# A change to a kernel

A Trainium2 kernel in raw Bass. Each change is traced through the code before it is run; then its result is given, and at the end why.

## The inputs

From the reference program:

~~~python
D_MODEL = 1024
BATCH = 1
SEQ = 512
DEPTH = 4
DEC_BATCH = 8
DEC_SEQ = 1
PAST_LEN = 1024
PAGE_SIZE = 128
N_MIXERS = 3
N_NSA = (DEPTH + 2) // 3
N_GDN = (DEPTH + 1) // 3
N_LRU = DEPTH // 3
NSA_DH = 64
NSA_HEADS = D_MODEL // NSA_DH
NSA_HPG = 4
NSA_KV = NSA_HEADS // NSA_HPG
NSA_Q = NSA_HEADS * NSA_DH
NSA_KVW = NSA_KV * NSA_DH
NSA_IN = NSA_Q + 6 * NSA_KVW + 3 * NSA_HEADS
ROT_DIM = NSA_DH // 4
ROPE_THETA = 500000.0
L_CMP = 32
L_SEL = 64
N_SEL = 16
WINDOW = 512
Q_BLOCK = 128
GDN_DK = 128
GDN_DV = 128
GDN_HEADS = D_MODEL // GDN_DV
GDN_QK = GDN_HEADS * GDN_DK
GDN_VW = GDN_HEADS * GDN_DV
GDN_CONV = 4
GDN_CONV_CH = 2 * GDN_QK + GDN_VW
GDN_IN = GDN_CONV_CH + GDN_VW + 2 * GDN_HEADS
GDN_CHUNK = 64
D_RNN = D_MODEL
LRU_BLOCKS = 8
LRU_BW = D_RNN // LRU_BLOCKS
LRU_CONV = 4
LRU_C = 8.0
D_FF = ((8 * D_MODEL // 3 + 127) // 128) * 128
FFN_CONV = 3
EPS = 1e-6
NEG = -1e30
FORCE = 1e4
kernel_name = 'nsa_gdn_rglru_hybrid_step'
~~~

The reference program's inputs, by name, type and shape:

~~~text
x_prompt: float32 [1, 512, 1024]
x_sample: float32 [8, 1, 1024]
cache_nsa_cmp: float32 [2, 80, 128, 2, 4, 64]
cache_nsa_sel: float32 [2, 80, 128, 2, 4, 64]
state_nsa_win: float32 [2, 8, 512, 2, 4, 64]
state_gdn_S: float32 [1, 8, 8, 128, 128]
state_gdn_conv: float32 [1, 8, 3, 3072]
state_lru_h: float32 [1, 8, 1024]
state_lru_conv: float32 [1, 8, 3, 1024]
state_ffn_conv: float32 [4, 8, 2, 5632]
page_table: int32 [8, 8]
norm_mix_g: float32 [4, 1024]
norm_ffn_g: float32 [4, 1024]
norm_final_g: float32 [1024]
nsa_w_in: float32 [2, 1024, 2608]
nsa_cmp_pe: float32 [2, 2, 32, 64]
nsa_cmp_w: float32 [2, 2, 32, 64, 64]
nsa_w_out: float32 [2, 1024, 1024]
gdn_w_in: float32 [1, 1024, 4112]
gdn_conv_w: float32 [1, 4, 3072]
gdn_A_log: float32 [1, 8]
gdn_dt_bias: float32 [1, 8]
gdn_norm_g: float32 [1, 128]
gdn_w_out: float32 [1, 1024, 1024]
lru_w_in: float32 [1, 1024, 2048]
lru_conv_w: float32 [1, 4, 1024]
lru_conv_b: float32 [1, 1024]
lru_w_ga: float32 [1, 8, 128, 128]
lru_b_ga: float32 [1, 1024]
lru_w_gx: float32 [1, 8, 128, 128]
lru_b_gx: float32 [1, 1024]
lru_lambda: float32 [1, 1024]
lru_w_out: float32 [1, 1024, 1024]
ffn_w_in: float32 [4, 1024, 5632]
ffn_conv_w: float32 [4, 3, 5632]
ffn_w_out: float32 [4, 2816, 1024]
~~~

## The kernel

This version passes the check below. Parts that the changes do not touch are left out, as marked.

~~~python
from contextlib import ExitStack
import concourse.bass as bass
from concourse import mybir
F32 = mybir.dt.float32
F32R = mybir.dt.float32r
BF16 = mybir.dt.bfloat16
I32 = mybir.dt.int32
ACT = mybir.ActivationFunctionType
ALU = mybir.AluOpType
AX = mybir.AxisListType.X
P = 128
D = 1024
KT = D // P
T = 512
B = 8
N = T + B
H = N // 2
# ... lines 18 to 21 left out
CH = 128
NCH = T // CH
HEADS = 16
# ... lines 25 to 27 left out
PCMP = T // 32
# ... lines 29 to 36 left out
class Steps:
    def __init__(self, eng, sem):
        self.eng, self.sem, self.n, self.at = eng, sem, 0, 0
# ... lines 40 to 42 left out
    def settle(self):
        self.eng.wait_ge(self.sem, self.at + self.n)
def flat(ap):
    return ap.rearrange("p o n -> p (o n)")
# ... lines 47 to 54 left out
    def sb(self, name, shape, dt=F32):
        return self.ctx.enter_context(self.nc.sbuf_tensor(f"{self.prefix}_{name}_sb", shape, dt))
# ... lines 57 to 60 left out
    def ps(self, name, shape, dt=F32):
# ... lines 62 to 65 left out
class Squares:
    def __init__(self, sc, g, ps, added):
        self.g, self.ps, self.added = g, ps, added
# ... lines 69 to 86 left out
    def pe(self, pe, ones, last):
        src = self.g.square[:, (KT - 1) % 2, :] if last else self.g.rstd[:, :]
# ... lines 89 to 103 left out
class Norm:
    def __init__(self, sc, g, gain, parts=None):
# ... lines 106 to 109 left out
        self.lo_done = sc.sem("x_lo_done")
# ... lines 111 to 122 left out
    def lead(self, act, kt):
        act.wait_ge(self.normed, kt + 1)
        act.activation(self.hi[:, kt, :], self.g.xn[:, kt, :], ACT.Copy).then_inc(self.hi_done, 1)
    def rest(self, dve, kt):
        dve.wait_ge(self.hi_done, kt + 1)
        dve.tensor_tensor(self.lo[:, kt, :], self.g.xn[:, kt, :], self.hi[:, kt, :], ALU.subtract).then_inc(self.lo_done, 1)
# ... lines 129 to 133 left out
class Weights:
    def __init__(self, sc, cols, raws, slots, place=None):
        self.raws, self.slots, self.cols = raws, slots, cols
# ... lines 137 to 144 left out
        self.lo_done = sc.sem("w_lo_done")
# ... lines 146 to 153 left out
    def load_pieces(self, sp, src):
        for c in range(4):
            for u in range(2):
                sp.dma_start(self.raw[:, u, c * 2 * P:(c + 1) * 2 * P],
                             src(u)[:, c * 2 * P:(c + 1) * 2 * P]).then_inc(self.piece_in[c], 16)
# ... lines 159 to 162 left out
    def rest_piece(self, pool, c):
        pool.wait_ge(*((self.hi_done, 2) if c == 3 else (self.piece_hi, c + 1)))
        ins = pool.tensor_tensor(self.piece(self.lo, c), self.piece(self.raw, c), self.piece(self.hi, c), ALU.subtract)
        ins.then_inc(*((self.lo_done, 2) if c == 3 else (self.piece_lo, 1)))
# ... lines 167 to 176 left out
    def project_first(self, pe, out, norm, projected):
        for kt in range(KT):
            if kt % 2 == 0:
                pe.wait_ge(*((self.lo_done, 2) if kt == 6 else (self.piece_lo, kt // 2 + 1)))
            pe.wait_ge(norm.lo_done, kt + 1)
            part = slice(kt * P, (kt + 1) * P)
# ... lines 183 to 187 left out
    def load(self, sp, u, src, cols=None, parts=None):
        if u >= self.raws:
            sp.wait_ge(self.lo_done, u - self.raws + 1)
# ... lines 191 to 193 left out
        sp.dma_start(raw, src).then_inc(self.raw_in[u % self.raws], 16)
    def lead(self, act, u):
        skipped = 1 if u % self.raws < self.early else 0
        act.wait_ge(self.raw_in[u % self.raws], 16 * (u // self.raws + 1 - skipped))
        act.activation(self.hi[:, u % self.slots], self.raw[:, u % self.raws], ACT.Copy).then_inc(self.hi_done, 1)
    def rest(self, eng, u):
        eng.wait_ge(self.hi_done, u + 1)
        eng.tensor_tensor(self.lo[:, u % self.slots], self.raw[:, u % self.raws], self.hi[:, u % self.slots],
                          ALU.subtract).then_inc(self.lo_done, 1)
    def project(self, pe, u, out, norm):
        pe.wait_ge(self.lo_done, u + 1)
        for kt in range(KT):
            part = slice(kt * P, (kt + 1) * P)
# ... lines 207 to 209 left out
def load_stage(nc, d, g):
    with ExitStack() as ctx:
        sc = Scope(nc, ctx, "load")
        other = sc.sb("other_half", [P, 2, P])
        ones = sc.sb("ones", [P, P])
        ps = sc.ps("ps", [P, 2, 512])
# ... lines 216 to 222 left out
        def _(sp):
            for c in range(4):
                sp.dma_start(g.xt[:, 2 * c:2 * c + 2], d["x_t"][:, 2 * c:2 * c + 2]).then_inc(x_in[c], 16)
            sp.dma_start(g.const[:], d["consts"]).then_inc(loaded, 16)
# ... lines 227 to 258 left out
def ffn_stage(nc, d, o, g, layer):
    groups = ((0, 12), (12, 10))
    with ExitStack() as ctx:
        sc = Scope(nc, ctx, f"ffn{layer}")
# ... lines 263 to 274 left out
        ps = sc.ps("ps", [P, 2, 2, 2, 512])
# ... lines 276 to 280 left out
        lo_done = sc.sem("lo_done")
# ... lines 282 to 286 left out
        joined = sc.sem("joined")
# ... lines 288 to 303 left out
        def pairs(eng, gi, pair):
            n = groups[gi][1]
            pair(0, True, False)
            with eng.Fori(1, n // 2 - 1) as i:
                pair(i, False, False)
            pair(n // 2 - 1, False, True)
# ... lines 310 to 312 left out
        def _(sp):
            def w_in_load(f, gi):
                s = f[1] % 2
                if not starts(f):
                    sp.wait_ge(lo_done, at(f, 1, 8 * gi - 1))
                src = d["ffn_w_in"][layer, bass.ds(at(f, 1, 0), 1)].rearrange("o p n -> p (o n)")
                sp.dma_start(raw[:, s], src).then_inc(raw_in[s], 16)
            for gi, (f0, n) in enumerate(groups):
                if gi:
                    w_in_load((0, f0), gi)
                else:
                    for c in range(4):
                        sp.dma_start(piece(raw[:, 0], c), piece(d["ffn_w_in"][layer, 0], c)).then_inc(piece_in[c], 16)
                w_in_load((0, f0 + 1), gi)
                if gi == 0:
                    sp.dma_start(conv_w[:], d["ffn_conv_w"][layer]).then_inc(small_in, 16)
                    sp.dma_start(state[:], d["ffn_state"][layer]).then_inc(small_in, 16)
                with sp.Fori(1, n // 2) as i:
                    w_in_load((i, f0), gi), w_in_load((i, f0 + 1), gi)
                for m in range(KT):
                    sp.wait_ge(lo_done, f0 + n + 8 * gi + m - 1)
                    sp.dma_start(raw[:, m % 2, 0:n * P], d["ffn_w_out"][layer, m, :, f0 * P:(f0 + n) * P]).then_inc(raw_in[m % 2], 16)
            sp.wait_ge(joined, FT)
            sp.dma_start(o["ffn_last"][layer], last[:]).then_inc(stored, 16)
            sp.dma_start(o["ffn_old"][layer], state[:, :, 1, :]).then_inc(stored, 16)
# ... lines 338 to 343 stand in the diff
            pool.wait_ge(kept, 16 * (2 * B // 4))
        @block.tensor
        def _(pe):
            def three(bank, w, xh, xl, start, stop):
                for k, (wp, xp) in enumerate(((w_hi, xh), (w_hi, xl), (w_lo, xh))):
                    for h in range(2):
                        mm = pe.matmul(psf[:, bank + h, 0:H], wp[:, w[0], w[1]:w[1] + P], xp[:, h * H:(h + 1) * H],
                                       start=start and k == 0, stop=stop and k == 2)
                return mm
            def first_tile():
                for kt in range(KT):
                    if kt % 2 == 0:
                        pe.wait_ge(*((lo_done, 1) if kt == 6 else (piece_lo, kt // 2 + 1)))
                    pe.wait_ge(norm.lo_done, kt + 1)
                    for vg in range(2):
                        mm = three(2 * vg, (0, (vg * KT + kt) * P), norm.hi[:, kt], norm.lo[:, kt], kt == 0, kt == KT - 1)
                        if kt == KT - 1:
                            mm.then_inc(projected, 1)
            def tile(f, gi):
# ... lines 363 to 365 left out
                pe.wait_ge(lo_done, at(f, 1, 8 * gi + 1))
# ... lines 367 to 373 left out
            for gi, (f0, n) in enumerate(groups):
# ... lines 375 to 377 left out
                for m in range(KT):
                    pe.wait_ge(lo_done, f0 + n + 8 * gi + m + 1)
                    if m == 0:
                        pe.wait_ge(copied, 2 * (f0 + n) - 2)
                        pe.wait_ge(joined, f0 + n - 2)
                    if m >= 3:
                        pe.wait_ge(added, KT * gi + m - 2)
                    for k in range(n):
                        if m == 0 and k >= n - 2:
                            pe.wait_ge(joined, f0 + k + 1)
# ... lines 388 to 393 left out
        def _(act):
            def split(gi, s, size, f=None, c=None):
# ... lines 396 to 398 left out
                act.activation(w_hi[:, s, 0:size], raw[:, s, 0:size], ACT.Copy).then_inc(hi_done, 1)
            norm.lead(act, 0)
            for c in range(4):
                act.wait_ge(piece_in[c], 16)
                ins = act.activation(piece(w_hi[:, 0], c), piece(raw[:, 0], c), ACT.Copy)
# ... lines 404 to 409 left out
            def copy(f):
                s = f[1] % 2
                for vg in range(2):
                    if not starts(f):
                        if vg == 0:
                            act.wait_ge(joined, at(f, 1, -1))
                        act.wait_ge(convolved, at(f, 2, vg - 3))
                    act.wait_ge(projected, at(f, 2, vg + 1))
                    src = ps[:, s, vg, :, 0:H]
                    act.activation(pre[:, s, vg, 2:2 + N].rearrange("p (h n) -> p h n", h=2), src, ACT.Copy)
# ... lines 420 to 425 left out
            for gi, (f0, n) in enumerate(groups):
                def pair(i, first, last_pair):
# ... lines 428 to 445 left out
        def _(dve):
            own = Steps(dve, dve_own)
            def split(s, size, count):
                dve.wait_ge(hi_done, count)
                dve.tensor_tensor(w_lo[:, s, 0:size], raw[:, s, 0:size], w_hi[:, s, 0:size], ALU.subtract).then_inc(lo_done, 1)
            dve.memset(pre[:, :, :, 0:2], 0.0).then_inc(zeroed, 1)
            def piece_rest(c):
                dve.wait_ge(*((hi_done, 1) if c == 3 else (piece_hi, c + 1)))
                ins = dve.tensor_tensor(piece(w_lo[:, 0], c), piece(raw[:, 0], c), piece(w_hi[:, 0], c), ALU.subtract)
                ins.then_inc(*((lo_done, 1) if c == 3 else (piece_lo, 1)))
# ... lines 456 to 471 left out
            def join(f, f0):
# ... lines 473 to 476 left out
                if not starts(f):
                    dve.wait_ge(joined, at(f, 1, 0))
# ... lines 479 to 481 left out
                dve.tensor_tensor(flat(inner_lo[:, k, :]), product[:, :], flat(inner_hi[:, k, :]), ALU.subtract).then_inc(joined, 1)
            for gi, (f0, n) in enumerate(groups):
                base = 6 * f0
                def pair(i, first, last_pair):
# ... lines 486 to 505 left out
class OutProjection:
    def __init__(self, sc, g, ps, w, first, hi, lo):
        self.g, self.ps, self.w, self.first = g, ps, w, first
        self.hi, self.lo = hi, lo
        self.hi_done = sc.sem("y_hi_done")
        self.lo_done = sc.sem("y_lo_done")
# ... lines 512 to 517 left out
    def lead(self, act, y, kt):
        act.activation(self.hi[:, kt, :], y[:, kt, :], ACT.Copy).then_inc(self.hi_done, 1)
    def rest(self, dve, y, kt):
        dve.wait_ge(self.hi_done, kt + 1)
        dve.tensor_tensor(self.lo[:, kt, :], y[:, kt, :], self.hi[:, kt, :], ALU.subtract).then_inc(self.lo_done, 1)
    def tile(self, pe, m, kt):
        if kt == 0:
            pe.wait_ge(self.w.lo_done, self.first + m + 1)
            if m >= 3:
                pe.wait_ge(self.added, m - 2)
        slot, part = (self.first + m) % self.w.slots, slice(kt * P, (kt + 1) * P)
        mm = three_products(pe, lambda h: self.ps[:, 2 * (m % 3) + h, 0:H], self.w.hi[:, slot, part],
                            self.w.lo[:, slot, part], self.hi[:, kt], self.lo[:, kt], kt == 0, kt == KT - 1)
# ... lines 531 to 542 left out
    def pe(self, pe, then=lambda: None):
        for kt in range(KT):
            pe.wait_ge(self.lo_done, kt + 1)
# ... lines 546 to 583 left out
def lru_stage(nc, d, o, g):
    with ExitStack() as ctx:
        sc = Scope(nc, ctx, "lru")
# ... lines 587 to 604 left out
        ps = sc.ps("ps", [P, 8, 512])
# ... lines 606 to 667 left out
        def _(act):
# ... lines 669 to 674 left out
            def halves(ap):
# ... lines 676 to 690 left out
            for n in range(KT):
# ... lines 692 to 702 left out
                act.activation(halves(raw[:, n % 3, :]), ps[:, 2:4, 0:H], ACT.Copy).then_inc(copied, 1)
# ... lines 704 to 714 left out
        def _(dve):
# ... lines 716 to 732 left out
            def recur(n):
                s = n % 2
                bb, decay = root[:, s], a[:, s]
# ... lines 736 to 772 left out
GH = 8
GR = 40
def gdn_project(nc, d, o, g, v):
    with ExitStack() as ctx:
        sc = Scope(nc, ctx, "gdnp")
# ... lines 778 to 781 left out
        decay = sc.sb("decay", [GH, 1])
# ... lines 783 to 789 left out
        ps = sc.ps("ps", [P, 8, 512])
# ... lines 791 to 875 left out
        def _(act):
# ... lines 877 to 880 left out
            for h in range(GH):
                for t in range(3):
# ... lines 883 to 894 left out
                    src = ps[:, 2 * (at % 3):2 * (at % 3) + 2, 0:H]
# ... lines 896 to 928 left out
        def _(dve):
            own = Steps(dve, dve_own)
            dve.memset(pre[:, :, 0:3], 0.0)
            dve.memset(v.rows[:, :], 0.0).then_inc(zeroed, 1)
# ... lines 933 to 950 left out
            def scale(h, t):
                dve.wait_ge(spread, 2 * h + t + 1)
                x = qkv[t][:, h, :].rearrange("p (h n) -> p h n", h=2)
                dve.scalar_tensor_tensor(x, x, CH ** -0.5 if t == 0 else 1.0, ps[:, 6:8, 0:H], ALU.mult,
                                         ALU.mult).then_inc(scaled, 1)
            z, s, out = soft[:, 3, :], soft[:, 2, :], v.rows[0:GH, :]
# ... lines 957 to 960 left out
            def soften(h):
# ... lines 962 to 988 left out
                if h == 6:
                    own.did(dve.tensor_scalar(soft[:, 0, :], soft[:, 1, :], decay[:, 0:1], -1.0, ALU.mult, ALU.mult))
                    own.did(dve.memset(soft[:, 2, 0:CH], 1.0))
                    own.settle()
                    for c in range(NCH):
                        sl = slice(c * CH, (c + 1) * CH)
                        dve.tensor_tensor_scan(v.rows[0:GH, sl], soft[:, 2, 0:CH], soft[:, 0, sl], 0.0, ALU.mult, ALU.add)
                    dve.tensor_copy(v.rows[0:GH, T:N], soft[:, 0, T:N]).then_inc(cum_done, 1)
            def rest(at):
                if at + 2 < 4 * GH:
                    w.rest(dve, at + 2)
            for h in range(GH):
                rest(4 * h)
                taps(h, 0)
                rest(4 * h + 1)
                taps(h, 1)
                if h:
                    scale(h - 1, 0)
                rest(4 * h + 2)
                if h:
                    scale(h - 1, 1)
                taps(h, 2)
                rest(4 * h + 3)
                soften(h)
                dve.wait_ge(rooted, h + 1)
                dve.reciprocal(rs[:, :], rs[:, :]).then_inc(inverted, 1)
# ... lines 1015 to 1034 stand in the diff
        act_did = [sc.sem(f"act_did{x}") for x in range(2)]
        dve_did = [sc.sem(f"dve_did{x}") for x in range(2)]
        cleared = sc.sem("cleared")
        stored = sc.sem("stored")
# ... lines 1039 to 1051 stand in the diff
            def products(x, bank, lhs, rhs):
                for j in range(4):
                    mm = pe.matmul(ps[:, x, bank, j, :], lhs(j), rhs(j), start=True, stop=True)
# ... lines 1055 to 1108 stand in the diff
                        pe.matmul(ps[:, x, 3, j, :], state[:, x, j, :], buf["q_exp"][:, x, j, :], start=True, stop=False)
                        mm = pe.matmul(ps[:, x, 3, j, :], buf["u"][:, x, j, :], buf["attn"][:, x, j, :],
                                       start=False, stop=True)
                    mm.then_inc(pe_did[x], 1)
                    after(pe, "dve", x, "k_left", c)
                    products(x, 1, lambda j: buf["k_left"][:, x, j, :], lambda j: buf["u"][:, x, j, :])
        @block.scalar
# ... lines 1116 to 1122 stand in the diff
                    run(x, buf["exp_g"][:, x], ps[:, x, 0], ACT.Exp)
                for x in range(2):
                    after(act, "dve", x, "decay", c)
                    run(x, buf["decay"][:, x], buf["decay"][:, x], ACT.Exp)
                for x in range(2):
                    after(act, "pe", x, "turn_l", c)
                    run(x, buf["lower"][:, x], ps[:, x, 0])
# ... lines 1130 to 1144 stand in the diff
                for x in range(2):
                    after(act, "pe", x, "solve", c)
                    run(x, buf["u"][:, x], ps[:, x, 2])
        @block.vector
# ... lines 1149 to 1168 stand in the diff
                for x in range(2):
                    tt(x, buf["q_exp"][:, x], chunk(v.q, x, c), buf["exp_g"][:, x])
                    after(dve, "dve", x, "k_beta", c)
                    tt(x, buf["k_exp"][:, x], buf["k_beta"][:, x], buf["exp_g"][:, x])
                for x in range(2):
                    after(dve, "act", x, "exp_decay", c)
# ... lines 1175 to 1207 stand in the diff
                    tt(x, buf["rhs"][:, x], buf["rhs"][:, x], ps[:, x, 1], ALU.subtract)
                for x in range(2):
                    after(dve, "pe", x, "turn_k", c)
                    tt(x, buf["k_left"][:, x], ps[:, x, 0], wide(buf["decay"][:, x, :, CH - 1:CH]))
                for x in range(2):
                    after(dve, "pe", x, "out", c)
                    dve.tensor_copy(chunk(v.y, x, c), ps[:, x, 3]).then_inc(dve_did[x], 1)
                    tt(x, state[:, x], state[:, x], wide(buf["exp_g"][:, x, :, CH - 1:CH]))
                for x in range(2):
                    after(dve, "pe", x, "update", c)
                    after(dve, "dve", x, "decay_s", c)
                    tt(x, state[:, x], state[:, x], ps[:, x, 1], ALU.add)
        @block.sync
        def _(sp):
            for x in range(2):
                after(sp, "dve", x, None, NCH)
            sp.dma_start(o["gdn_state_p"], state[:]).then_inc(stored, 16)
            sp.wait_ge(stored, 16)
SQ = 16
def gdn_samples(nc, d, o, g, v):
    with ExitStack() as ctx:
        sc = Scope(nc, ctx, "gdns")
# ... lines 1230 to 1233 left out
        eg, beta, u, t1, t2, dot = [sc.sb(n, [P, pairs]) for n in ("exp_g", "beta", "u", "t1", "t2", "dot")]
# ... lines 1235 to 1237 left out
        ps = sc.ps("ps", [P, 8, 512])
        zeroed = sc.sem("zeroed")
        states_in = [sc.sem(f"states_in{k}") for k in range(4)]
        packed = sc.sem("packed")
# ... lines 1242 to 1254 left out
        def cols(t):
# ... lines 1256 to 1259 left out
        def _(sp):
            for k in range(4):
                sl = slice(k * SQ, (k + 1) * SQ)
# ... lines 1263 to 1272 left out
        def _(pe):
            for h in range(GH):
                pe.matmul(ps[:, 0, B * h:B * h + B], v.spread[:, h, :], v.rows[:, T:N], start=True, stop=True)
            for h in range(GH):
                mm = pe.matmul(ps[:, 1, B * h:B * h + B], v.spread[:, GH + h, :], v.rows[:, T:N], start=True, stop=True)
            mm.then_inc(spread, 1)
            pe.wait_ge(packed, 2)
            pe.matmul(ps[:, 2, 0:pairs], g.ones, qk[:, :], start=True, stop=True).then_inc(spread, 1)
            pe.transpose(ps[0:pairs, 3, 0:P], kq[:, :, 0], g.ident).then_inc(turned, 1)
# ... lines 1282 to 1287 left out
            pe.transpose(ps[0:pairs, 5, 0:P], u[:, :], g.ident).then_inc(turned, 1)
# ... lines 1289 to 1300 left out
        def _(act):
            act.wait_ge(spread, 1)
            act.activation(eg[:, :], ps[:, 0, 0:pairs], ACT.Exp)
            act.activation(beta[:, :], ps[:, 1, 0:pairs], ACT.Copy).then_inc(act_done, 1)
            act.wait_ge(turned, 1)
            act.activation(k_t[0:pairs, :], ps[0:pairs, 3, 0:P], ACT.Copy).then_inc(turned_copied, 1)
            act.wait_ge(turned, 2)
            act.activation(u_t[:, :], ps[0:pairs, 5, 0:P], ACT.Copy).then_inc(turned_copied, 1)
        @block.vector
        def _(dve):
            own = Steps(dve, dve_own)
            dve.tensor_copy(kq[:, :, 0].rearrange("p (h b) -> p h b", b=B), cols(v.k))
            dve.tensor_copy(kq[:, :, 1].rearrange("p (h b) -> p h b", b=B), cols(v.q)).then_inc(packed, 1)
            dve.tensor_tensor(by_head(qk[:, :]), cols(v.k), cols(v.q), ALU.mult).then_inc(packed, 1)
# ... lines 1315 to 1329 left out
            def spread_rows(k):
# ... lines 1331 to 1333 left out
                rows = u_t[:, :].rearrange("p (o c) -> p o c", o=1).to_broadcast([pairs, SQ, P])
                dve.tensor_tensor(spread_u[0:pairs, k % 2], rows, at, ALU.mult).then_inc(masked, 1)
            spread_rows(0)
            for k in range(4):
                if k < 3:
                    spread_rows(k + 1)
                part = state[:, k * SQ:(k + 1) * SQ, :]
# ... lines 1341 to 1346 left out
def gdn_out(nc, d, o, g, v):
    with ExitStack() as ctx:
        sc = Scope(nc, ctx, "gdno")
        ps = sc.ps("ps", [P, 8, 512])
# ... lines 1351 to 1355 left out
        rows = sc.sb("rows", [P, N])
# ... lines 1357 to 1405 left out
        def _(dve):
            own = Steps(dve, dve_own)
            flat_rows = to_row[:].rearrange("p a b -> p (a b)")
            dve.memset(rows[:, :], 0.0).then_inc(made, 1)
# ... lines 1410 to 1414 left out
            dve.reciprocal(rows[0:GH, :], rows[0:GH, :]).then_inc(inverted, 1)
# ... lines 1416 to 1430 left out
        sc = Scope(nc, ctx, "gdn")
        v = Shared()
        v.q, v.k, v.v, v.gate = [sc.sb(n, [P, GH, N]) for n in ("q", "k", "v", "gate")]
        v.rows = sc.sb("rows", [P, N])
        v.cum_tok = sc.sb("cum_tok", [P, NCH, GH])
# ... lines 1436 to 1442 left out
def halves(ap):
# ... lines 1444 to 1446 left out
VC = 280
def sample_queries(dve, out, q):
    for gp in range(2):
        rows = out[:, gp, :].rearrange("p (h x) -> p h x", h=2)[:, :, 0:P].rearrange("p h (l c) -> p h l c", c=32)
        for g2 in range(2):
            half = slice(64 * g2, 64 * g2 + 64)
# ... lines 1453 to 1461 left out
def sample_loads(nc, eng, d, v, j, k, strips, kv_in):
    c, h, vals = k % 6 // 2, k % 2, k // 6
    for l in strips:
        slot = v.ring[:, k % 2 * 4 + l, :]
        if is_window(k):
            eng.dma_start(slot, d["win_state"][j, 4 * h + l, :, vals * 1024:(vals + 1) * 1024]).then_inc(kv_in[k % 2], 16)
            continue
        at = (4 * h + l) * PAGES + 4 * c
# ... lines 1470 to 1475 left out
def nsa_base(nc, d, o, g, v, layer, j):
    order = [8, 9, 10, 11, 12, 13, 14, 15, 0, 1, 2, 3, 4, 5, 6, 7]
    first_turn = 4
    GROUPS, STEPS, FIRST = B + 1, 11, 5
# ... lines 1480 to 1484 left out
    with ExitStack() as ctx:
        sc = Scope(nc, ctx, f"nsab{j}")
# ... lines 1487 to 1495 left out
        ps = sc.ps("ps", [P, 8, 512])
# ... lines 1497 to 1501 left out
        swap, part = g.square, g.rstd
# ... lines 1503 to 1570 left out
        def _(sp):
# ... lines 1572 to 1580 left out
            def pages(b, half):
                if b == 1 and half == 0:
                    sp.wait_ge(norm.lo_done, KT)
# ... lines 1584 to 1588 left out
                for p, page in enumerate(ids):
                    to = (4 * half + p) * 512
                    sp.dma_start(slots[b % 2][:, to:to + 512],
                                 flat(d["cmp_pages"][j, bass.ds(page, 1)].rearrange("o p n -> p o n"))).then_inc(pages_in[b % 2], 16)
            w.load_pieces(sp, w_in)
            sp.dma_start(v.table[:], d["page_table"]).then_inc(v.table_in, 16)
            for u in range(1, 22):
# ... lines 1596 to 1601 left out
                if u == 2:
                    for kv in range(2):
                        for g2 in range(2):
                            half = slice(64 * g2, 64 * g2 + 64)
                            sp.dma_start(w_cmp[half, kv], d["nsa_w_cmp"][j, half, kv, :, half]).then_inc(w_cmp_in, 16)
# ... lines 1607 to 1618 left out
            sp.dma_start(o["nsa_v"][j], v.vtn[:, 0:NCH]).then_inc(v.stored, 16)
            sp.dma_start(o["nsa_v_new"][j], v.vtn[0:B, NCH]).then_inc(v.stored, 16)
            sp.wait_ge(stored, 16)
        @block.tensor
        def _(pe):
            made = 0
            def compress_to(limit):
                nonlocal made
                for x in range(made, limit):
# ... lines 1628 to 1635 left out
                    cols = 64 if n else 40
                    for kv in range(2):
                        for g2 in range(2):
                            rows = slice(64 * g2, 64 * g2 + 64)
# ... lines 1640 to 1646 left out
            for u in range(2, 16):
                if u >= 3:
                    pe.wait_ge(copied, u - 2)
                pe.wait_ge(w.lo_done, u + 1)
                for kt in range(KT):
                    cols = slice(kt * P, (kt + 1) * P)
# ... lines 1653 to 1656 left out
                    if u >= FIRST:
                        n, step = (u - FIRST) * KT + kt, 0
                        n, step = n // STEPS, n % STEPS
                        compress_to(32 * n + 8 * sum(step >= at for at in (3, 5, 8, 10)))
            def v_step(p, kt):
                u, k = [(16 + m, kt - k0) for m, (q, k0, n) in enumerate(v_units) if q == p and k0 <= kt < k0 + n][0]
                if k == 0:
                    pe.wait_ge(w.lo_done, u + 1)
                if p == 0 and kt == KT - 1:
                    pe.wait_ge(padded, 1)
                cols = slice(k * VC, (k + 1) * VC)
                w_hi, w_lo = w.hi[:, u % 2, cols], w.lo[:, u % 2, cols]
                for tt in range(5):
                    if kt == 0:
                        pe.wait_ge(*((copied, 16) if p == 0 else (v_copied, tt + 1)))
# ... lines 1672 to 1767 left out
        def _(act):
# ... lines 1769 to 1779 left out
            def own_blocks(n, t0, pages):
                src = [ps[:, 6 + g2, t0 * 8:(t0 + pages) * 8].rearrange("p (t g c) -> p g t c", g=2, c=4) for g2 in range(2)]
# ... lines 1782 to 1807 left out
            def c_store(k):
                act.wait_ge(c_scored, k + 1)
                act.activation(c_turn[:, k, :], ps[:, 5, :], ACT.Copy).then_inc(c_stored, 1)
            def v_copies(p):
# ... lines 1812 to 1814 left out
                for tt in range(5):
                    rows = slice(0, P if tt < 4 else B)
                    src = ps[rows, tt, 0:VC]
# ... lines 1818 to 1838 left out
            act.activation(v.cmp_v[:, :, :].rearrange("p a (g n) -> p a g n", g=2),
                           ps[0:PCMP, 7, 0:2 * P].rearrange("p (a g n) -> p a g n", a=2, g=2)[:, :, ::-1, :],
                           ACT.Copy).then_inc(cv_copied, 1)
            act.wait_ge(s_shifted, 1)
            act.activation(prob, prob, ACT.Exp, bias=nmax[:, 0:1], accum_out=total[:, 0:1]).then_inc(s_exped, 1)
            for m in range(2):
                act.wait_ge(c_turned, m + 1)
                act.activation(v.pct[:, 2 * m:2 * m + 2].rearrange("p i k n -> p (i k n)"), ps[:, 5, :],
                               ACT.Copy).then_inc(c_copied, 1)
                if m == 0:
                    act.wait_ge(s_turned, 1)
                    act.activation(prob_t[:, :, :].rearrange("p h n -> p (h n)"), ps[:, 6, 0:2 * P], ACT.Copy).then_inc(s_copied, 1)
            act.wait_ge(cv_turned, 2)
            act.activation(v_tok[:, :, :].rearrange("p h (a g n) -> p (h a) g n", a=2, g=2),
                           ps[:, 7, :].rearrange("p (h g n) -> p h g n", h=4, g=2)[:, :, ::-1, :], ACT.Copy).then_inc(cv_copied, 1)
# ... lines 1854 to 1863 left out
        def _(dve):
# ... lines 1865 to 1894 left out
            for u in range(first_turn, 16):
                w.rest(dve, u + 2)
                rotate(order[u], u - first_turn)
                if u == 9:
                    dve.wait_ge(cmp_copied, 1)
                    own.settle()
                    for g2 in range(2):
                        half = slice(64 * g2, 64 * g2 + 64)
# ... lines 1903 to 1905 left out
            rows = g.ident.rearrange("p (l h c) -> p l h c", h=2, c=16)
# ... lines 1907 to 1916 left out
            mask = g.cmp_mask.rearrange("p (i o c) -> p i o c", o=1, c=PCMP).to_broadcast([P, NCH, HEADS, PCMP])
# ... lines 1918 to 1988 left out
def nsa_attend(nc, d, o, g, v, j):
    units = [(i, t) for i in range(NCH) for t in range(KT)]
    steps = 2 * len(units)
    SEL, WIN = PAGES * P, 4 * P
    with ExitStack() as ctx:
        sc = Scope(nc, ctx, f"nsat{j}")
# ... lines 1995 to 2012 left out
        ps = sc.ps("ps", [P, 8, 512])
# ... lines 2014 to 2043 left out
        def sample_rows(y):
            rows = ps[:, 7, 0:P].rearrange("p (l h a g j) -> p h g a j l", l=4, h=2, a=2, g=2)
            for h in range(2):
                for g2 in range(2):
                    half = slice(64 * g2, 64 * g2 + 64)
# ... lines 2049 to 2068 left out
        def _(pe):
            def scores(s):
# ... lines 2071 to 2073 left out
                for g2 in range(2):
                    half = slice(64 * g2, 64 * g2 + 64)
                    pe.matmul(ps[:, 2 * (s % 2) + g2, 0:(i + 1) * P], v.qr[half, t, i * P:(i + 1) * P],
                              v.kv[half, 2 * (s % 2) + t // 4, 0:(i + 1) * P], start=True, stop=False)
                for k in range(2):
                    for g2 in range(2):
                        half = slice(64 * g2, 64 * g2 + 64)
# ... lines 2081 to 2135 left out
            def sample_turns(q):
# ... lines 2137 to 2141 left out
                src = s_win[:, 0:WIN] if q == 2 else s_sel[:, 512 * q:512 * q + 512]
# ... lines 2143 to 2272 left out
        def _(dve):
# ... lines 2274 to 2306 left out
            def rest(u):
                i, t = units[u]
                dve.wait_ge(out_hi, u + 1)
                cols = slice(i * P, (i + 1) * P)
# ... lines 2311 to 2337 left out
            def sample_join():
# ... lines 2339 to 2341 left out
                for br, gp in ((0, 1), (1, 0), (1, 1), (2, 0), (2, 1)):
                    src = v.out_c[:, P:2 * P] if br == 0 else ps[:, 7, 256 * (br - 1) + P * gp:256 * (br - 1) + P * (gp + 1)]
# ... lines 2344 to 2383 left out
        self.ap, self.at = ap, 0
# ... lines 2385 to 2390 left out
        sc = Scope(nc, ctx, f"nsa{j}")
# ... lines 2392 to 2420 left out
        sc = Scope(nc, ctx, "final")
# ... lines 2422 to 2437 left out
def const(g, name):
    a, b = CONST_AT[name]
    return g.const[:, a:b]
# ... lines 2441 to 2448 left out
        sc = Scope(nc, ctx, "all")
# ... lines 2450 to 2452 left out
        g.const = sc.sb("consts", [P, CONST_COLS])
# ... lines 2454 to 2461 left out
        g.ident, g.ones, g.neg_upper, g.strict_t, g.same16, g.pair16, g.pair32, g.pair64 = [
            const(g, n) for n in ("ident", "ones", "neg_upper", "strict_t", "same16", "pair16", "pair32", "pair64")]
# ... lines 2464 to 2504 left out
def rope_tables():
    import numpy as np
    half = 8
    inv = np.float32(500000.0) ** (-np.arange(half, dtype=np.float32) / np.float32(half))
# ... lines 2509 to 2523 left out
def lay_out(i):
# ... lines 2525 to 2565 left out
    cols = np.concatenate([order] + [kv0 + 256 * k + np.arange(256) for k in (0, 1, 2, 4)])
# ... lines 2567 to 2643 left out
~~~

## The check

Each version is built for the chip and then run in the instruction-level simulator with its race detector on. The run must end, and the outputs must be finite and agree with the reference within bounds. A version can fail by a data race, a semaphore race, a deadlock, NaN or inf, wrong values, a read of memory that it has not written, or a refusal by the build. The simulator fills memory that was never written with NaN and refuses most reads of bytes that still belong to an earlier tile. The race detector takes semaphore waits and drains, with what follows from them, as order. Queue order serves between TensorE's matmuls and transposes, except in the row-tile case below; on another engine it does not order a compute instruction's write after an earlier compute instruction's read, whatever the distance. It also counts as data races, when nothing orders them, two engines on one PSUM bank and 32-partition quadrant, reads included; two matmuls from different row tiles of one tiling mode into one bank and quadrant; and two Pool instructions in which different Q7 cores both read or both write the same 16 partitions, the cores being counted from each operand's start partition. A wait on an engine's compute instruction covers its earlier compute instructions. Most reads of SBUF or PSUM bytes last written under another tensor's name are refused, padding included.

## Change 1, to the kernel above

~~~diff
--- before.py
+++ after.py
@@ -338,6 +338,7 @@
             sp.wait_ge(stored, 32)
         @block.gpsimd
         def _(pool):
+            pool.wait_ge(lo_done, 6)
             for b in range(2 * B // 4):
                 at = 2 * B // 4 * layer + b
                 pool.dma_start(o["win_kept"][at // B, at % B], d["win_state"][at // B, at % B]).then_inc(kept, 16)
@@ -1015,20 +1016,23 @@
             scale(GH - 1, 0), scale(GH - 1, 1)
             dve.wait_ge(turned, 1)
             dve.tensor_copy(v.cum_tok[:, :, :], ps[:, 4, 0:NCH * GH].rearrange("p (c h) -> p c h", c=NCH))
+HALF = CH // 2
 def gdn_chunks(nc, d, o, g, v):
     pe_steps = ["spread_g", "spread_b", "qk", "kk", "turn_l", "square0", "square_t0", "grow0", "square1", "square_t1",
                 "grow1", "square2", "grow2", "pair0", "turn0", "join0", "pair1", "turn1", "join1", "pair2",
                 "turn2", "join2", "turn_v", "k_state", "solve", "turn_k", "out", "update"]
     act_steps = ["exp_g", "exp_decay", "lower", "power0", "power_t0", "power1", "power_t1", "power2", "paired0", "inv0",
                  "paired1", "inv1", "paired2", "inv2", "v_tok", "u"]
-    dve_steps = ["k", "k_beta", "v_beta", "decay", "q_exp", "k_exp", "attn", "lower_t", "strict", "power_t", "inv_t",
-                 "power", "grown0", "grown1", "grown2", "mask0", "joined0", "mask1", "joined1", "mask2", "joined2",
+    dve_steps = ["k_beta", "v_beta", "decay", "q_exp", "k_exp", "attn", "lower_t", "strict", "power_t", "inv_t",
+                 "power", "grown0", "grown1", "grown2", "masks", "joined0", "joined1", "joined2",
                  "rhs", "k_left", "store_o", "decay_s", "add_s"]
     with ExitStack() as ctx:
         sc = Scope(nc, ctx, "gdnc")
-        names = ("k", "exp_g", "decay", "k_beta", "q_exp", "k_exp", "v_beta", "lower_t", "attn", "lower", "power",
-                 "power_t", "inv_t", "inv", "mask", "u", "rhs", "k_left")
+        names = ("exp_g", "decay", "k_beta", "q_exp", "k_exp", "v_beta", "lower_t", "attn", "lower",
+                 "full_t", "u", "rhs", "k_left")
         buf = {n: sc.sb(n, [P, 2, 4, CH]) for n in names}
+        buf.update({n: sc.sb(n, [P, 2, 4, HALF]) for n in ("power", "power_t", "inv_t", "inv", "part", "mask0", "mask1")})
+        packed = {n: sc.sb(f"{n}_packed", [P, HALF]) for n in ("ident", "strict_t", "same16", "pair16", "pair32")}
         state = sc.sb("state", [P, 2, 4, CH])
         ps = sc.ps("ps", [P, 2, 4, 4, CH])
         pe_did = [sc.sem(f"pe_did{x}") for x in range(2)]
@@ -1039,13 +1043,15 @@
         block = ctx.enter_context(nc.Block())
         def after(eng, who, x, step, c):
             sem, steps = {"pe": (pe_did, pe_steps), "act": (act_did, act_steps), "dve": (dve_did, dve_steps)}[who]
-            eng.wait_ge(sem[x], c * len(steps) + (steps.index(step) + 1 if step else 0))
+            if c or step:
+                eng.wait_ge(sem[x], c * len(steps) + (steps.index(step) + 1 if step else 0))
         def chunk(t, x, c):
-            return t[:, 4 * x:4 * x + 4, bass.ds(c * CH, CH)]
+            return t[:, 4 * x:4 * x + 4, c * CH:(c + 1) * CH]
         def wide(col):
             return col.to_broadcast([P, 4, CH])
-        def mask(m):
-            return m.rearrange("p (o c) -> p o c", o=1).to_broadcast([P, 4, CH])
+        def mask(name):
+            return packed[name][:, :].rearrange("p (o c) -> p o c", o=1).to_broadcast([P, 4, HALF])
+        low, high = slice(0, HALF), slice(HALF, P)
         @block.tensor
         def _(pe):
             pe.wait_ge(cleared, 1)
@@ -1055,54 +1061,83 @@
                 mm.then_inc(pe_did[x], 1)
             def turns(x, bank, src):
                 for j in range(4):
-                    mm = pe.transpose(ps[:, x, bank, j, :], src[:, x, j, :], g.ident)
+                    mm = pe.transpose(ps[:, x, bank, j, :], src(j), g.ident)
                 mm.then_inc(pe_did[x], 1)
-            with pe.Fori(0, NCH) as c:
-                cols = bass.ds(c * CH, CH)
+            def half_products(x, bank, lhs, rhs):
+                for j in range(4):
+                    for half in (low, high):
+                        mm = pe.matmul(ps[half, x, bank, j, low], lhs[half, x, j, :], rhs[half, x, j, :],
+                                       start=True, stop=True)
+                mm.then_inc(pe_did[x], 1)
+            def half_turns(x, bank, src, halves):
+                for j in range(4):
+                    for half in halves:
+                        mm = pe.matmul(ps[half, x, bank, j, low], src[half, x, j, low], g.ident[half, half], start=True, stop=True)
+                return mm
+            for c in range(NCH):
+                cols = slice(c * CH, (c + 1) * CH)
                 for x in range(2):
                     after(pe, "dve", x, None, c)
                     after(pe, "act", x, None, c)
                     products(x, 0, lambda j: v.spread[:, 4 * x + j, :], lambda j: v.rows[:, cols])
                     products(x, 1, lambda j: v.spread[:, GH + 4 * x + j, :], lambda j: v.rows[:, cols])
                 for x in range(2):
-                    after(pe, "dve", x, "k", c)
-                    products(x, 3, lambda j: buf["k"][:, x, j, :], lambda j: flat(v.q[:, 4 * x + j:4 * x + j + 1, cols]))
+                    products(x, 3, lambda j: v.k[:, 4 * x + j, cols], lambda j: v.q[:, 4 * x + j, cols])
                 for x in range(2):
                     after(pe, "dve", x, "k_beta", c)
-                    products(x, 2, lambda j: buf["k"][:, x, j, :], lambda j: buf["k_beta"][:, x, j, :])
+                    for j in range(4):
+                        pe.matmul(ps[low, x, 2, j, :], v.k[:, 4 * x + j, c * CH:c * CH + HALF], buf["k_beta"][:, x, j, :], start=True, stop=True)
+                        mm = pe.matmul(ps[high, x, 2, j, low], v.k[:, 4 * x + j, c * CH + HALF:(c + 1) * CH], buf["k_beta"][:, x, j, high],
+                                       start=True, stop=True)
+                    mm.then_inc(pe_did[x], 1)
                 for x in range(2):
                     after(pe, "dve", x, "strict", c)
-                    turns(x, 0, buf["lower_t"])
+                    half_turns(x, 0, buf["lower_t"], (low, high))
+                    for j in range(4):
+                        mm = pe.matmul(ps[high, x, 0, j, high], buf["lower_t"][low, x, j, high], g.ident[low, low], start=True, stop=True)
+                    mm.then_inc(pe_did[x], 1)
                 for e in range(3):
                     for x in range(2):
                         if e == 0:
                             after(pe, "dve", x, "power", c)
                         else:
                             after(pe, "act", x, f"power_t{e - 1}", c)
-                        products(x, 2, lambda j: buf["power_t"][:, x, j, :], lambda j: buf["power"][:, x, j, :])
+                        half_products(x, 2, buf["power_t"], buf["power"])
                         if e < 2:
-                            products(x, 3, lambda j: buf["power"][:, x, j, :], lambda j: buf["power_t"][:, x, j, :])
+                            half_products(x, 3, buf["power"], buf["power_t"])
                     for x in range(2):
                         after(pe, "act", x, f"power{e}", c)
                         after(pe, "dve", x, "inv_t" if e == 0 else f"grown{e - 1}", c)
-                        products(x, 1, lambda j: buf["power"][:, x, j, :], lambda j: buf["inv_t"][:, x, j, :])
-                for m in range(3):
+                        half_products(x, 1, buf["power"], buf["inv_t"])
+                for m in range(2):
                     for x in range(2):
-                        after(pe, "dve", x, "grown2" if m == 0 else f"joined{m - 1}", c)
-                        after(pe, "dve", x, f"mask{m}", c)
-                        products(x, 2, lambda j: buf["mask"][:, x, j, :], lambda j: buf["inv_t"][:, x, j, :])
-                        turns(x, 3, buf["inv_t"])
+                        after(pe, "dve", x, "masks" if m == 0 else "joined0", c)
+                        half_products(x, 2, buf[f"mask{m}"], buf["inv_t"])
+                        half_turns(x, 3, buf["inv_t"], (low, high)).then_inc(pe_did[x], 1)
                     for x in range(2):
                         after(pe, "act", x, f"inv{m}", c)
-                        products(x, 1, lambda j: buf["inv"][:, x, j, :], lambda j: buf["u"][:, x, j, :])
-                for x in range(2):
-                    turns(x, 0, buf["v_beta"])
+                        half_products(x, 1, buf["inv"], buf["part"])
+                for x in range(2):
+                    after(pe, "dve", x, "joined1", c)
+                    for j in range(4):
+                        mm = pe.matmul(ps[low, x, 2, j, low], buf["lower"][high, x, j, high], buf["full_t"][high, x, j, high],
+                                       start=True, stop=True)
+                    mm.then_inc(pe_did[x], 1)
+                    half_turns(x, 3, buf["full_t"], (low,)).then_inc(pe_did[x], 1)
+                for x in range(2):
+                    after(pe, "act", x, "inv2", c)
+                    for j in range(4):
+                        mm = pe.matmul(ps[low, x, 1, j, low], buf["inv"][low, x, j, :], buf["part"][low, x, j, :],
+                                       start=True, stop=True)
+                    mm.then_inc(pe_did[x], 1)
+                for x in range(2):
+                    turns(x, 0, lambda j: buf["v_beta"][:, x, j, :])
                     after(pe, "dve", x, "joined2", c)
                     products(x, 1, lambda j: buf["k_exp"][:, x, j, :], lambda j: state[:, x, j, :])
                 for x in range(2):
                     after(pe, "dve", x, "rhs", c)
-                    products(x, 2, lambda j: buf["inv_t"][:, x, j, :], lambda j: buf["rhs"][:, x, j, :])
-                    turns(x, 0, buf["k"])
+                    products(x, 2, lambda j: buf["full_t"][:, x, j, :], lambda j: buf["rhs"][:, x, j, :])
+                    turns(x, 0, lambda j: v.k[:, 4 * x + j, cols])
                 for x in range(2):
                     after(pe, "act", x, "u", c)
                     for j in range(4):
@@ -1116,7 +1151,7 @@
         def _(act):
             def run(x, out, src, func=ACT.Copy):
                 act.activation(out, src, func).then_inc(act_did[x], 1)
-            with act.Fori(0, NCH) as c:
+            for c in range(NCH):
                 for x in range(2):
                     after(act, "dve", x, None, c)
                     after(act, "pe", x, "spread_g", c)
@@ -1130,15 +1165,16 @@
                 for e in range(3):
                     for x in range(2):
                         after(act, "pe", x, f"square_t{e}" if e < 2 else "square2", c)
-                        run(x, buf["power"][:, x], ps[:, x, 2])
+                        run(x, buf["power"][:, x], ps[:, x, 2, :, low])
                         if e < 2:
-                            run(x, buf["power_t"][:, x], ps[:, x, 3])
+                            run(x, buf["power_t"][:, x], ps[:, x, 3, :, low])
                 for m in range(3):
                     for x in range(2):
                         after(act, "pe", x, f"pair{m}", c)
-                        run(x, buf["u"][:, x], ps[:, x, 2])
+                        rows = low if m == 2 else slice(0, P)
+                        run(x, buf["part"][rows, x], ps[rows, x, 2, :, low])
                         after(act, "pe", x, f"turn{m}", c)
-                        run(x, buf["inv"][:, x], ps[:, x, 3])
+                        run(x, buf["inv"][rows, x], ps[rows, x, 3, :, low])
                 for x in range(2):
                     after(act, "pe", x, "turn_v", c)
                     run(x, buf["rhs"][:, x], ps[:, x, 0])
@@ -1149,20 +1185,20 @@
         def _(dve):
             def tt(x, out, a, b, op=ALU.mult):
                 dve.tensor_tensor(out, a, b, op).then_inc(dve_did[x], 1)
+            for name, t in packed.items():
+                for half in (low, high):
+                    dve.tensor_copy(t[half, :], const(g, name)[half, half])
+            dve.memset(buf["full_t"][:].rearrange("p x j c -> p (x j c)"), 0.0)
             dve.memset(state[:], 0.0).then_inc(cleared, 1)
             dve.wait_ge(cleared, 1)
-            with dve.Fori(0, NCH) as c:
-                for x in range(2):
-                    after(dve, "pe", x, None, c)
-                    dve.tensor_copy(buf["k"][:, x], chunk(v.k, x, c)).then_inc(dve_did[x], 1)
+            for c in range(NCH):
                 for x in range(2):
                     after(dve, "pe", x, "spread_b", c)
-                    after(dve, "dve", x, "k", c)
-                    tt(x, buf["k_beta"][:, x], buf["k"][:, x], ps[:, x, 1])
+                    tt(x, buf["k_beta"][:, x], chunk(v.k, x, c), ps[:, x, 1])
                     tt(x, buf["v_beta"][:, x], chunk(v.v, x, c), ps[:, x, 1])
                     after(dve, "act", x, "exp_g", c)
                     for j in range(4):
-                        at = v.cum_tok[:, bass.ds(c, 1), 4 * x + j:4 * x + j + 1].rearrange("p a b -> p (a b)")
+                        at = v.cum_tok[:, c, 4 * x + j:4 * x + j + 1]
                         ins = dve.scalar_tensor_tensor(buf["decay"][:, x, j, :], ps[:, x, 0, j, :], at,
                                                        g.neg_upper, ALU.subtract, ALU.add)
                     ins.then_inc(dve_did[x], 1)
@@ -1175,33 +1211,39 @@
                     after(dve, "pe", x, "qk", c)
                     tt(x, buf["attn"][:, x], ps[:, x, 3], buf["decay"][:, x])
                     after(dve, "pe", x, "kk", c)
-                    tt(x, buf["lower_t"][:, x], ps[:, x, 2], buf["decay"][:, x])
+                    dve.tensor_tensor(buf["lower_t"][high, x, :, low], ps[high, x, 2, :, low], buf["decay"][high, x, :, high], ALU.mult)
+                    tt(x, buf["lower_t"][low, x], ps[low, x, 2], buf["decay"][low, x])
                 for x in range(2):
                     after(dve, "dve", x, "lower_t", c)
-                    tt(x, buf["lower_t"][:, x], buf["lower_t"][:, x], mask(g.strict_t))
+                    tt(x, buf["lower_t"][:, x, :, low], buf["lower_t"][:, x, :, low], mask("strict_t"))
                 for x in range(2):
                     after(dve, "dve", x, "strict", c)
-                    dve.scalar_tensor_tensor(buf["power_t"][:, x], buf["lower_t"][:, x], -1.0, mask(g.same16),
+                    dve.scalar_tensor_tensor(buf["power_t"][:, x], buf["lower_t"][:, x, :, low], -1.0, mask("same16"),
                                              ALU.mult, ALU.mult).then_inc(dve_did[x], 1)
                 for x in range(2):
                     after(dve, "dve", x, "power_t", c)
-                    tt(x, buf["inv_t"][:, x], buf["power_t"][:, x], mask(g.ident), ALU.add)
+                    tt(x, buf["inv_t"][:, x], buf["power_t"][:, x], mask("ident"), ALU.add)
                 for x in range(2):
                     after(dve, "act", x, "lower", c)
-                    dve.scalar_tensor_tensor(buf["power"][:, x], buf["lower"][:, x], -1.0, mask(g.same16),
+                    dve.scalar_tensor_tensor(buf["power"][:, x], buf["lower"][:, x, :, low], -1.0, mask("same16"),
                                              ALU.mult, ALU.mult).then_inc(dve_did[x], 1)
                 for e in range(3):
                     for x in range(2):
                         after(dve, "pe", x, f"grow{e}", c)
-                        tt(x, buf["inv_t"][:, x], buf["inv_t"][:, x], ps[:, x, 1], ALU.add)
-                for m, pair in enumerate((g.pair16, g.pair32, g.pair64)):
-                    for x in range(2):
-                        if m:
-                            after(dve, "pe", x, f"pair{m - 1}", c)
-                        tt(x, buf["mask"][:, x], buf["lower"][:, x], mask(pair))
-                    for x in range(2):
-                        after(dve, "pe", x, f"join{m}", c)
-                        tt(x, buf["inv_t"][:, x], buf["inv_t"][:, x], ps[:, x, 1], ALU.subtract)
+                        tt(x, buf["inv_t"][:, x], buf["inv_t"][:, x], ps[:, x, 1, :, low], ALU.add)
+                for x in range(2):
+                    dve.tensor_tensor(buf["mask0"][:, x], buf["lower"][:, x, :, low], mask("pair16"), ALU.mult)
+                    tt(x, buf["mask1"][:, x], buf["lower"][:, x, :, low], mask("pair32"))
+                for x in range(2):
+                    after(dve, "pe", x, "join0", c)
+                    tt(x, buf["inv_t"][:, x], buf["inv_t"][:, x], ps[:, x, 1, :, low], ALU.subtract)
+                for x in range(2):
+                    after(dve, "pe", x, "join1", c)
+                    dve.tensor_tensor(buf["full_t"][high, x, :, high], buf["inv_t"][high, x], ps[high, x, 1, :, low], ALU.subtract)
+                    tt(x, buf["full_t"][low, x, :, low], buf["inv_t"][low, x], ps[low, x, 1, :, low], ALU.subtract)
+                for x in range(2):
+                    after(dve, "pe", x, "join2", c)
+                    dve.tensor_scalar(buf["full_t"][low, x, :, high], ps[low, x, 1, :, low], -1.0, None, ALU.mult).then_inc(dve_did[x], 1)
                 for x in range(2):
                     after(dve, "act", x, "v_tok", c)
                     after(dve, "pe", x, "k_state", c)
~~~

### Trace

1. The diff, hunk by hunk.
 - ffn `gpsimd`: adds `pool.wait_ge(lo_done, 6)` before the `win_kept` DMAs.
 - Names: `HALF = 64`. `dve_steps` loses "k" and "mask0..2" and gains "masks". Buffers `k` and `mask` go. `full_t`, half-width `power, power_t, inv_t, inv, part, mask0, mask1` and the `packed` constants come in.
 - `after` skips a wait when `c` is 0 and `step` is None. `chunk` and `cols` become static, and `mask(name)` is half-width.
 - PE: `half_products` and `half_turns` are added; kk, turn_l, squares, pairs, joins and turn_v are rewritten, and the `Fori` becomes a Python loop.
 - ACT: copies narrow to `low` columns, and m == 2 uses `low` rows only.
 - DVE: packed copies, a `full_t` memset, half-width arithmetic, and a joined2 that negates into `full_t[low, x, :, high]`.

2. Does the Pool wait end? `lo_done` in the ffn stage gets one increment per DVE split, from piece 3 and from `split(...)`. The PE waits for values up to `f0 + n + 8*gi + m + 1`, far above 6. DVE does not wait on Pool in the printed lines, and DVE is the only printed incrementer, so 6 is reached.

3. Do step counts agree? PE per chunk and x: spread_g, spread_b, qk, kk, turn_l, then 8 for squares and grows, pair0/turn0/join0, pair1/turn1/join1, pair2/turn2/join2, turn_v, k_state, solve, turn_k, out, update. That is 28 increments, in list order. In turn_l the first `half_turns` result gets no increment; only the last `mm` does, so one.
 DVE: kk yields one increment, because the high `tensor_tensor` has none and the low goes through `tt`. The `mask0` product has none and `mask1` gives "masks". In joined1 the high write has none. Total 22, matching the list. ACT keeps 16.

4. First reads of the new buffers. `packed` is copied, and `full_t` zeroed, before the `cleared` increment that DVE itself waits for. `full_t[high, x, :, low]` stays zero, which solve needs. `lower_t[high, x, :, high]` is never written. The readers are `src[half, x, j, low]`, the `[low, x, j, high]` matmul, and DVE on `low` columns, so none touches it.
 ACT's `lower` copy reads all of `ps[:, x, 0]`. The corner `[low, j, high]` still holds spread_g values from this chunk, finite, and nothing reads that corner of `lower`. kk leaves `ps[high, x, 2, j, high]` unread too.

5. Operand legality. `half_products` has K = 64 at start partition 0 or 64 and M = 64 at output partition 0 or 64, so each position matches its operands. DVE pairs such as `ps[high]` with `decay[high]` start in the same quadrant. These give no refusal.

6. Which tile writes which bank? `ps` is `[P, 2, 4, 4, CH]` fp32, so each (x, bank) is 4*128*4 = 2048 bytes, exactly one PSUM bank. All four j and both column halves of (x, bank) share it.
 - `half_products`: low rows (row tile 0) write partitions 0-63; high rows (row tile 64) write 64-127. Two row tiles, disjoint quadrants.
 - kk: both matmuls have K = 128, so there is one row range.
 - pair2: `lower[high...]`, row tile 64, writes `ps[low, x, 2]`, quadrants 0-1. The earlier row-tile-0 writes there were pair1's. The PE has since waited for "joined1", which follows DVE's wait on join1, so pair1 is complete.
 - turn2 writes bank 3 low and join2 bank 1 low, each from row tile 0, after joined1 and inv2.

7. turn_l, x = 0, c = 0. `half_turns(x, 0, buf["lower_t"], (low, high))` runs j = 0..3 with `pe.matmul(ps[half, x, bank, j, low], src[half, x, j, low], g.ident[half, half], ...)`. The high matmul of j = 3 reads partitions 64-127 (row tile 64, 64 by 64) and writes `ps[64:128, 0, 0, 3, 0:64]`: bank (0,0), quadrants 2 and 3.
 The next PE instruction is `pe.matmul(ps[high, x, 0, j, high], buf["lower_t"][low, x, j, high], g.ident[low, low], ...)` with j = 0. It reads partitions 0-63 (row tile 0, also 64 by 64) and writes `ps[64:128, 0, 0, 0, 64:128]`: the same bank and quadrants 2 and 3.
 Are the two ordered? The only wait is `after(pe, "dve", x, "strict", c)`, ahead of both. No increment or wait lies between them. Disjoint columns do not help: the Trainium skill's PSUM page says different row tiles may not access one PSUM bank at the same time and leaves synchronisation to software, and that two such writes into one bank and quadrant raise the collision error. Queue order is no order for the detector either between two matmuls from different row tiles of one tiling mode into one bank and quadrant.
 So this is a race, for x = 0 and x = 1 in every chunk.

8. Could something else order them? The intervening matmul of `half_turns` on the low half precedes the high one, and the j loop ends on high. Nothing on another engine is awaited. The question stays open against the code.

9. Remaining hazards. Buffer reuse: `part` is rewritten after pair{m}, which PE issues after joined{m-1}, hence after join{m-1} read it. `inv_t` is rewritten after join0, which covers pair0 and turn0. qk in chunk 0 needs no dropped wait, since `k` is now `v.k`; later chunks first wait on the full DVE count. turn_l overwrites bank 0 only after "strict", which covers exp_g and decay reads. The algebra of joined2 (negated product of the lower-right inverse, the off-diagonal block and the upper inverse) is the usual block inverse.

10. Weighing: counts, initialisation and values hold. The turn_l pair in step 7 conflicts on every schedule, as neighbouring instructions from row tiles 64 and 0 into quadrants 2-3 of one bank. The forecast is a data race of the PSUM bank kind, met in the first chunk.

Verdict before the run: it fails with a data race (chance of passing: 6 in 100).

### Result

The version failed with a data race.

~~~text
PsumBankConflict: PSUM bank conflict (core 0): PE WRITE(gdnc_ps) and the earlier PE WRITE(gdnc_ps) both use PSUM bank 0, partitions 64-95, and nothing orders them: the earlier instruction is PE instruction #8690 and engine PE is only synchronized with PE instructions through #8682. PSUM collision: two Tensor Engine matmuls from different row tiles (stationary operands at SBUF partitions 64 and 0, tiling mode 64x64) write the same PSUM bank quadrant (partitions 64-127 and 64-127) without ordering. The PE array runs different row tiles of one tiling mode concurrently; on trn2 this is NRT error 1004 (PSUM_COLLISION) at 4 or more fp32 columns per matmul and silently wrong sums at 1-2 columns.
Prior Instruction I-15909 :  PE Matmult out=[dt.float32@gdnc_ps_set+262528:[[4096, 64], [1, 64]]] in=[dt.float32@all_consts_sb_set+96064:[[1500, 64], [1, 64]], dt.float32@gdnc_lower_t_sb_set+65920:[[1024, 64], [1, 64]]] start_tensor_calc=True stop_tensor_calc=True tile_size=(64, 64) tile_position=(64, 64) 
Current Instruction I-15910 :  PE Matmult out=[dt.float32@gdnc_ps_set+262208:[[4096, 64], [1, 64]]] in=[dt.float32@all_consts_sb_set:[[1500, 64], [1, 64]], dt.float32@gdnc_lower_t_sb_set+64:[[1024, 64], [1, 64]]] start_tensor_calc=True stop_tensor_calc=True tile_size=(64, 64) tile_position=(0, 64) 
~~~

## Trying a fix

Step 7 found this fault. I-15909 is the high matmul of j = 3 in `half_turns`, tile position (64, 64). I-15910 is the corner matmul of j = 0, tile position (0, 64). Both write partitions 64-127 of bank 0, and PE is synchronized only through #8682. A completion wait between the groups is missing.

~~~diff
--- before.py
+++ after.py
@@ -1019,5 +1019,5 @@
 HALF = CH // 2
 def gdn_chunks(nc, d, o, g, v):
-    pe_steps = ["spread_g", "spread_b", "qk", "kk", "turn_l", "square0", "square_t0", "grow0", "square1", "square_t1",
+    pe_steps = ["spread_g", "spread_b", "qk", "kk", "turn_half", "turn_l", "square0", "square_t0", "grow0", "square1", "square_t1",
                 "grow1", "square2", "grow2", "pair0", "turn0", "join0", "pair1", "turn1", "join1", "pair2",
                 "turn2", "join2", "turn_v", "k_state", "solve", "turn_k", "out", "update"]
@@ -1093,5 +1093,6 @@
                 for x in range(2):
                     after(pe, "dve", x, "strict", c)
-                    half_turns(x, 0, buf["lower_t"], (low, high))
+                    half_turns(x, 0, buf["lower_t"], (low, high)).then_inc(pe_did[x], 1)
+                    after(pe, "pe", x, "turn_half", c)
                     for j in range(4):
                         mm = pe.matmul(ps[high, x, 0, j, high], buf["lower_t"][low, x, j, high], g.ident[low, low], start=True, stop=True)
~~~

The increment sits on the last row-tile-64 matmul, and PE waits for it before the first corner matmul, for each `x` and chunk. `pe_steps` grows to 29 names, matching 29 increments, so `after` shifts every later count by itself. The bank-2 change of row tile at pair2 already follows "joined1". The remaining risk is a second fault, in ordering or in values, that this early stop hid; the traced waits and block algebra show none. Chance of passing: 87 in 100.

The patched version passed the check.

The run confirms that the `turn_half` increment and wait order the two row tiles for both `x` and every chunk, with 29 PE counts; it passed in the simulator and was not run on a chip. The patch cures the fault. It gives up the overlap of the corner matmuls with `half_turns`, and for `x` = 0 it also holds back the `x` = 1 group, which PE issues later. The change stands otherwise.

## Why change 1 failed

The deciding rule is in the Trainium skill's PSUM page: different row tiles of one tiling mode may not write one bank and quadrant at once, and software has to order them. Before the change `turns` transposed over all 128 partitions, so there was one row tile and queue order served. By the PSUM page a chip is harmed: such writes raise error 1004 at 4 or more columns, and here there are 64.

The trace in hindsight. The forecast was right, and step 7 decided it by naming the exact pair.

Step 3 is false in "Total 22, matching the list": `dve_steps` after the change has 23 names, and the printed DVE code makes 23 increments per chunk and `x`, so the agreement still holds.

Step 2 leans on "in the printed lines" for the Pool wait, with DVE's loop partly left out. The patched version's pass closes that doubt for the checker, since it keeps that wait unchanged. It does the same for the DVE and ACT counts of step 3 and for the first reads of step 4, ACT's copy of all of `ps[:, x, 0]` included. The PE count was raised from 28 to 29 by the patch, in the list and in the code alike.

To carry over. When a full-array matmul or transpose is split into partition halves, list for each PSUM bank and quadrant the row tile of every write. Two writes there from different row tiles of one tiling mode need a wait on the completion of the earlier one or an explicit drain between them, or another bank or quadrant for one of them, even with disjoint columns.
